# A change to a kernel

A Trainium2 kernel in Tile. Each change is traced through the code before it is run; then its result is given, and at the end why.

## The inputs

From the reference program:

~~~python
D_MODEL = 1024
BATCH = 1
SEQ = 1024
DEPTH = 2
GRID_W = 64
CTX_LEN = 256
W_CONV = D_MODEL
W_LRU = D_MODEL
W_EVEN = W_CONV + W_LRU
N_LRU_HEADS = 8
LRU_HEAD_DIM = W_LRU // N_LRU_HEADS
CONV_WIDTH = 31
CONV_PAD = (15, 15)
SHORT_CONV_WIDTH = 4
SHORT_CONV_PAD = (2, 1)
LRU_C = 8.0
W_POOL = 2 * D_MODEL
POOL_WINDOWS = (2, 4, 8, 16)
N_POOL_GROUPS = len(POOL_WINDOWS)
POOL_GROUP_DIM = W_POOL // N_POOL_GROUPS
N_EVEN = (DEPTH + 1) // 2
N_ODD = DEPTH // 2
RMS_EPS = 1e-6
LN_EPS = 1e-5
kernel_name = "hybrid_conv_rglru_pool_prefix_dit"
_drawn_inputs = setup_inputs
def setup_inputs(seed: int = 0) -> dict:
    key = jax.random.key(seed)
    ks = jax.random.split(key, 32)
    f32 = jnp.float32
    def nrm(k, shape, s):
        return s * jax.random.normal(k, shape, f32)
    ua = jax.random.uniform(ks[20], (N_EVEN, 2, W_LRU), f32, 0.9, 0.999)
    pa = ua ** (1.0 / LRU_C)
    lam = jnp.log(pa) - jnp.log1p(-pa)
    return {
        "x": nrm(ks[0], (BATCH, SEQ, D_MODEL), 1.0),
        "c": nrm(ks[1], (BATCH, D_MODEL), 1.0),
        "ctx": nrm(ks[2], (BATCH, CTX_LEN, D_MODEL), 1.0),
        "c_ctx": nrm(ks[3], (D_MODEL,), 1.0),
        "norm_g": 1.0 + nrm(ks[4], (DEPTH, D_MODEL), 0.1),
        "mod_w": nrm(ks[5], (DEPTH, D_MODEL, 3 * D_MODEL), 0.5 * D_MODEL ** -0.5),
        "mod_b": nrm(ks[6], (DEPTH, 3 * D_MODEL), 0.02),
        "ev_w_in": nrm(ks[7], (N_EVEN, D_MODEL, 3 * W_CONV + 2 * W_LRU), D_MODEL ** -0.5),
        "ev_conv_w": nrm(ks[8], (N_EVEN, CONV_WIDTH, W_CONV), CONV_WIDTH ** -0.5),
        "ev_conv_b": nrm(ks[9], (N_EVEN, W_CONV), 0.02),
        "ev_ln_g": 1.0 + nrm(ks[10], (N_EVEN, W_CONV), 0.1),
        "ev_ln_b": nrm(ks[11], (N_EVEN, W_CONV), 0.02),
        "ev_sconv_w": nrm(ks[12], (N_EVEN, SHORT_CONV_WIDTH, W_LRU), SHORT_CONV_WIDTH ** -0.5),
        "ev_sconv_b": nrm(ks[13], (N_EVEN, W_LRU), 0.02),
        "ev_w_r": nrm(ks[14], (N_EVEN, 2, N_LRU_HEADS, LRU_HEAD_DIM, LRU_HEAD_DIM), LRU_HEAD_DIM ** -0.5),
        "ev_b_r": nrm(ks[15], (N_EVEN, 2, W_LRU), 0.02),
        "ev_w_i": nrm(ks[16], (N_EVEN, 2, N_LRU_HEADS, LRU_HEAD_DIM, LRU_HEAD_DIM), LRU_HEAD_DIM ** -0.5),
        "ev_b_i": nrm(ks[17], (N_EVEN, 2, W_LRU), 0.02),
        "ev_lam": lam,
        "ev_w_out": nrm(ks[18], (N_EVEN, W_EVEN, D_MODEL), W_EVEN ** -0.5),
        "od_w_in": nrm(ks[21], (N_ODD, D_MODEL, 2 * W_POOL), D_MODEL ** -0.5),
        "od_w_grp": nrm(ks[22], (N_ODD, N_POOL_GROUPS, POOL_GROUP_DIM, POOL_GROUP_DIM), POOL_GROUP_DIM ** -0.5),
        "od_scale": 1.0 + nrm(ks[23], (N_ODD, W_POOL), 0.1),
        "od_w_out": nrm(ks[24], (N_ODD, W_POOL, D_MODEL), W_POOL ** -0.5),
        "final_g": 1.0 + nrm(ks[25], (D_MODEL,), 0.1),
    }
def setup_inputs(seed=0):
    import zlib
    import numpy as np
    out = dict(_drawn_inputs(seed))
    spreads = {}
    factors = {'ctx': 9.584,
     'ev_conv_b': 8.0,
     'ev_ln_g': 6.256,
     'ev_ln_b': 32.485,
     'ev_b_r': 51.438,
     'ev_b_i': 25.016,
     'od_scale': 3.492}
    for name, (base, spread) in spreads.items():
        noise = np.random.default_rng([zlib.crc32(name.encode()), seed]).standard_normal(out[name].shape)
        drawn = base * np.exp(spread * noise) if base else spread * noise
        out[name] = __import__('jax').numpy.asarray(drawn.astype(out[name].dtype))
    for name, factor in factors.items():
        out[name] = (out[name] * factor).astype(out[name].dtype)
    return out
~~~

## The kernel

This version passes the check below. Parts that the changes do not touch are left out, as marked.

~~~python
from contextlib import ExitStack
import numpy as np
import concourse.bass as bass
import concourse.tile as tile
from concourse import mybir
from concourse._compat import with_exitstack
F32 = mybir.dt.float32
F32R = mybir.dt.float32r
AF = mybir.ActivationFunctionType
ALU = mybir.AluOpType
PSUM = bass.MemoryType.PSUM
P = 128
S = 1024
C = 256
E = C + S
D = 1024
KT = D // P
# ... lines 18 to 44 left out
def body(ctx, tc, xT, ctxT, cc, ccol, modT, modW, win, gw, wout, wu, grp, wg, wo1, small, edge, ident, outT):
# ... lines 46 to 61 left out
    def xtile(name, dt=F32):
        return xpool.tile([P, S], dt, tag="x", name=name)
# ... lines 64 to 84 left out
    def load(out, src):
        with ExitStack() as lctx:
            if chain[0] is not None:
                lctx.enter_context(tc.issue_after(chain[0].ins))
            d = nc.sync.dma_start(out, src)
            if chain[0] is not None:
                chain[0] = d
    def wload(src, name, eng, n=D, out=None):
        raw = wpool.tile([P, n], F32, tag="wr", name=f"wr_{name}")
        load(raw, src)
# ... lines 95 to 111 left out
        for _ in mm3_steps(ps, w, xs, cols, ks):
# ... lines 113 to 157 left out
    def rstd_cols(acc, name, idD, rpool, wn, marks=None):
        n = acc.shape[-1]
        nt = n // P
        ps, root = banks(f"ms_{name}", wn)
        r = rpool.tile([P, H // P], F32, tag=f"rc_{name}", name=f"rc_{name}")[:, :nt]
        for c in range(nt):
            nc.tensor.matmul(ps[:, c : c + 1], acc[:, c * P : (c + 1) * P], ones[:, 0:1], start=True, stop=True)
        root_done = nc.scalar.activation(r, ps[:, :nt], AF.Sqrt, bias=eps_r)
        if marks is not None:
            marks.append(root_done)
        nc.vector.reciprocal(r, r)
        t = ttile(f"dg_{name}")[:, :n]
        nc.vector.tensor_tensor(out=t.rearrange("p (c t) -> p c t", t=P),
                                in0=idD.unsqueeze(1).to_broadcast([P, nt, P]),
                                in1=r.unsqueeze(2).to_broadcast([P, nt, P]), op=mult)
        nc.tensor.matmul(root[:, :n], ones, t, start=True, stop=True)
        return root[:, :n]
    m0 = base.tile([P, 2, 3 * KT], F32, name="m0")
    a0 = base.tile([P, 2, KT], F32, name="a0")
    m1 = base.tile([P, 1, 3 * KT], F32, name="m1")
    a1 = base.tile([P, 1, KT], F32, name="a1")
    def mod_tile(t, l, m, raw, vecs, junk):
        for i, vec in enumerate(vecs):
            nc.vector.scalar_tensor_tensor(out=junk, in0=raw, scalar=1.0, in1=vec,
                                           op0=mult, op1=mult, accum_out=t[:, i, m : m + 1])
        n = len(vecs)
        v = t[:, :n, m]
        nc.vector.tensor_tensor(out=v, in0=v, in1=col(O_MB + l * 3 * KT + m).to_broadcast([P, n]), op=add)
    def mod_scale(t, a, l, k):
        n = t.shape[1]
        nc.vector.scalar_tensor_tensor(out=a[:, :, k], in0=t[:, :, KT + k], scalar=1.0,
                                       in1=col(O_NG + l * KT + k).to_broadcast([P, n]), op0=add, op1=mult)
    def load_c(i, t, part=slice(0, D)):
        nc.sync.dma_start(t, cc[i, part].partition_broadcast(P))
        nc.scalar.activation(t, t, AF.Silu)
    def fold(g, raw_tile, out_tile, g_tile, w_tile, kps):
        gh, gl = [], []
        raws = []
        for i in range(2):
            raws.append(raw_tile(f"graw_{g}_{i}"))
            load(raws[i], grp[g, i])
        yield
        for i, raw in enumerate(raws):
            th = g_tile(f"gh_{g}_{i}", F32R)
            tl = g_tile(f"gl_{g}_{i}", F32R)
            if g == 3:
                split_small(raw, th, tl)
            else:
                split(raw, th, tl, nc.vector)
            gh += [th[:, 0:H], th[:, H:D]]
            gl += [tl[:, 0:H], tl[:, H:D]]
        yield
        ws = []
        for n, kp in enumerate(kps):
            raw = wr_tile(f"wr_wu_{g}_{kp}")
            load(raw, wu[g, kp])
            ws.append([w_tile[n](f"w{c}_wu_{g}_{kp}", F32R) for c in "hl"])
            split_small(raw, *ws[n])
        yield
        for kp, (wh, wl) in zip(kps, ws):
            for s in range(2):
                ps = psum(f"fold_{g}_{kp}_{s}")
                for i in range(4):
                    kc = slice(i * 2 * P + s * P, i * 2 * P + (s + 1) * P)
                    for w, x in ((wh, gh), (wh, gl), (wl, gh)):
                        on("pe", nc.tensor.matmul, ps, w[:, kc], x[i], start=(i == 0 and w is wh and x is gh),
                           stop=(i == 3 and w is wl))
                        if (s, i, w) != (1, 3, wl):
                            yield
                dst = wfold[g][:, :, 2 * kp : 2 * kp + 2, :]
                o = out_tile(f"fo_{g}_{kp}_{s}")
                nc.scalar.copy(o, ps)
                nc.scalar.dma_start(dst[:, :, s, :].rearrange("m p c -> p m c"),
                                    o.rearrange("p (m c) -> p m c", c=P))
            yield
    def wr_tile(name):
        return wpool.tile([P, D], F32, tag="wr", name=name)
    fo_kept, fold_end, between = [], [None], []
    KP = KT // 2
    def fold_store():
# ... lines 238 to 243 stand in the diff
            raw = (whole_tile if g < 2 else xtile)(f"graw_{g}_{i}")
            load(raw, grp[g, i])
            if g:
                th, tl = g_tile(i)
                split_small(raw, th, tl)
                for t, l in ((th, gh), (tl, gl)):
                    l += [t[:, h] for h in HALF]
            else:
                gs += [raw[:, h] for h in HALF]
                if i == 0:
                    w0 = wpool.tile([P, D], F32, tag="wr", name="wu_0_0")
                    load(w0, wu[0, 0])
            if g == 1:
                yield
        if g != 1:
            yield
        for kp in kps:
            if g == 0:
                w = w0 if kp == 0 else wpool.tile([P, D], F32, tag=("wh", "wl", "wr")[kp - 1], name=f"wu_{g}_{kp}")
                if kp:
# ... lines 264 to 271 stand in the diff
            yield
            ps = [psum(f"fold_{g}_{kp}_{s}") for s in range(2)]
            n = len(parts)
            def part(s, p):
                for i in range(4):
                    kc = slice(i * 2 * P + s * P, i * 2 * P + (s + 1) * P)
                    with ExitStack() as octx:
                        if g == 1 and fold_end[0] is not None:
                            octx.enter_context(tc.issue_after(fold_end[0].ins))
                        mm = nc.tensor.matmul(ps[s], parts[p][0][:, kc], parts[p][1][i], start=(p + i == 0),
                                              stop=(p == n - 1 and i == 3))
                    if g == 1:
                        fold_end[0] = mm
            def result(s):
                dst = wfold[g][:, :, 2 * kp : 2 * kp + 2, :]
# ... lines 287 to 296 stand in the diff
                    if between:
                        between.pop(0)()
                result(s)
                if s == 0 and (g, kp) == (0, KP - 1):
                    yield
            yield
    EVAC = 1000
    cpool = tc.alloc_tile_pool(name="cpool", bufs=1)
    cth = [cpool.tile([P, D], F32R, name=f"cth{i}") for i in range(2)]
    ctl = [cpool.tile([P, D], F32R, name=f"ctl{i}") for i in range(2)]
    cL = cpool.tile([P, D], F32, name="cL")
    hh, hl, ch, cl = [], [], [], []
    with ExitStack() as sctx:
        fpool = sctx.enter_context(tc.tile_pool(name="fpool", bufs=8))
        gpool = sctx.enter_context(tc.tile_pool(name="gpool", bufs=4))
        spool = sctx.enter_context(tc.tile_pool(name="spool", bufs=1))
        sp = sctx.enter_context(tc.tile_pool(name="sp", bufs=1, space=PSUM))
        def fo_tile(name):
            return fpool.tile([P, H], F32, tag="fo", name=name)
        def g_tile(name):
            return gpool.tile([P, D], F32R, tag="g", name=name)
        def g_pair(g):
            return lambda i: (cth[i], ctl[i]) if g == 1 else [g_tile(f"g{n}_{g}_{i}") for n in "hl"]
        def whole_tile(name):
            return gpool.tile([P, D], F32, tag="g", name=name)
        folds = (u for g in range(3) for u in fold_early(g, EARLY[g], fo_tile, g_pair(g), whole_tile))
        def fold_some(n):
            for _ in range(n):
                next(folds, None)
        cps = [sp.tile([P, D], F32, name=f"c_{i}") for i in range(2)]
        cx = [spool.tile([P, D], F32, name=f"cx_{i}") for i in range(2)]
        xs = []
        acc = [atile("ssq0"), atile("ssq1")]
        ssq = psum("ssq")
        accc = spool.tile([P, C], F32, name="ssqc")
        def sumsq(acc_, v, n, first, name, eng):
            if first:
                nc.scalar.activation(acc_[:, :n], v, AF.Square)
            else:
                q = ttile(name)
                nc.scalar.activation(q[:, :n], v, AF.Square)
                eng.tensor_tensor(out=acc_[:, :n], in0=acc_[:, :n], in1=q[:, :n], op=add)
        junk = spool.tile([P, D], F32, name="junk")
        mraw = {}
        def load_mod(m):
            mraw[m] = dtile(f"mod0_{m}")
            load(mraw[m], modT[0, m])
        def factor(k, bias):
            nc.scalar.activation(a0[:, :, k], m0[:, :, KT + k], AF.Identity, scale=col(O_NG + k), bias=bias)
        small_steps = []
        def dots(m, held=False):
            raw = mraw.pop(m)
            for i in range(2):
                nc.vector.scalar_tensor_tensor(out=junk, in0=raw, scalar=1.0, in1=cps[i], op0=mult, op1=mult,
                                               accum_out=m0[:, i, m : m + 1])
            def step():
                with tc.high_priority(offset=EVAC):
                    if m < KT:
                        nc.scalar.activation(m0[:, :, m], m0[:, :, m], AF.Identity, bias=col(O_MB + m))
                    else:
                        factor(m - KT, mbng[:, m - KT : m - KT + 1])
            if held:
                small_steps.append(step)
            else:
                step()
        def modulation(k):
            for m in (k, KT + k):
                load_mod(m)
            for m in (k, KT + k):
                dots(m)
        idx = spool.tile([P, P], F32, name="idx")
        ccv = spool.tile([P, KT, 2], F32, name="ccv")
        rows_raw = {}
        def load_rows(j):
            for q in range(KT // KW):
                rows_raw[j, q] = dtile(f"modw_{j}_{q}")
                load(rows_raw[j, q][:, : KW * KR * P], modW[j, q])
        def mod_rows():
            whole = psum("modr")
            fold_end[0] = spread[0]
# ... lines 377 to 403 left out
        def modulate(k):
            t = xs[k]
            shift = m0[:, 0, k : k + 1]
            for h in range(2):
                nc.vector.scalar_tensor_tensor(out=t[:, HALF[h]], in0=t[:, HALF[h]], scalar=a0[:, 0, k : k + 1],
                                               in1=rx[h], op0=mult, op1=mult)
            th, tl = dtile(f"h0h_{k}", F32R), dtile(f"h0l_{k}", F32R)
            with tc.high_priority(offset=EVAC):
                high_[0] = nc.scalar.activation(th, t, AF.Identity, bias=shift)
            nc.vector.scalar_tensor_tensor(out=tl, in0=t, scalar=shift, in1=th.bitcast(F32), op0=add, op1=sub)
            hh.append(th)
            hl.append(tl)
        squared = [None] * 2
        def x_load(k):
            t = xtile(f"x_{k}")
            load(t, xT[k])
            xs.append(t)
# ... lines 421 to 447 left out
        def ctx_load(i):
            load(cx[i].rearrange("p (k n) -> p k n", n=C), ctxT[4 * i : 4 * i + 4].rearrange("k p n -> p k n"))
            if i == 0:
                csum.append(psum("csum"))
# ... lines 452 to 458 left out
                        nc.scalar.activation(q, v, AF.Square)
                        nc.vector.tensor_tensor(out=csum[0][:, :C] if i + q4 < 4 else accc, in0=csum[0][:, :C], in1=q, op=add)
        csum = []
        def ctx_scale():
            ps, rt = csum[0][:, C : 2 * C], ttile("sq_c")[:, :C]
            nc.tensor.matmul(ps, ones, accc, start=True, stop=True)
            nc.scalar.activation(rt, ps, AF.Sqrt, bias=eps_r)
            nc.vector.reciprocal(accc, rt)
            for k in range(KT):
                i, q4 = k // 4, k % 4
                cs = slice(q4 * C, (q4 + 1) * C)
                v, th, tl = [t[:, cs] for t in (cx[i], cth[i], ctl[i])]
                shift = m0[:, 1, k : k + 1]
                nc.vector.scalar_tensor_tensor(out=v, in0=v, scalar=a0[:, 1, k : k + 1], in1=accc, op0=mult, op1=mult)
                nc.scalar.activation(th, v, AF.Identity, bias=shift)
                nc.vector.scalar_tensor_tensor(out=tl, in0=v, scalar=shift, in1=th.bitcast(F32), op0=add, op1=sub)
                ch.append(th)
                cl.append(tl)
        def x_cols(h):
            n = H // P
            ps = psum(f"ms_x{h}")
            r = spool.tile([P, n], F32, name=f"rc_x{h}")
            for c in range(n):
                squared[1] = nc.tensor.matmul(ps[:, c : c + 1], acc[h][:, c * P : (c + 1) * P], ones[:, 0:1], start=True, stop=True)
            nc.scalar.activation(r, ps[:, :n], AF.Sqrt, bias=eps_r)
            nc.vector.reciprocal(r, r)
            t = ttile(f"dg_x{h}")
            nc.vector.tensor_tensor(out=t.rearrange("p (c t) -> p c t", t=P),
                                    in0=idx.unsqueeze(1).to_broadcast([P, n, P]),
                                    in1=r.unsqueeze(2).to_broadcast([P, n, P]), op=mult)
            return ps, t
        def x_spread(ps, t):
            spread[0] = nc.tensor.matmul(ps, ones, t, start=True, stop=True)
            return ps
        spread = [None]
        mbng = spool.tile([P, KD], F32, name="mbng")
        fold_some(1)
        load_mod(0)
        fold_some(2)
        load(sm[:, NL:], small[:, NL:])
        with tc.high_priority(offset=EVAC):
            decay_rates()
            nc.vector.scalar_tensor_tensor(out=mbng, in0=col(O_MB + KT, KD), scalar=1.0, in1=col(O_NG, KD),
                                           op0=add, op1=mult)
        dots(0, True)
        load_mod(KT)
        dots(KT, True)
        x_load(0)
        fold_some(2)
        x_load(1)
        load_mod(1)
        dots(1, True)
        x_load(2)
        load_mod(KT + 1)
        dots(KT + 1, True)
        x_load(3)
        fold_some(2)
        x_load(4)
        load_mod(2)
        dots(2, True)
        x_load(5)
        x_load(6)
        fold_some(2)
        x_load(7)
        load(ccv, ccol)
        nc.scalar.activation(ccv, ccv, AF.Silu)
        load(idx, ident)
        load_mod(KT + 2)
        dots(KT + 2, True)
        with tc.issue_after(squared[0].ins):
            nc.scalar.activation(a1[:, 0, 0:1], eps_l, AF.Sqrt)
            for step in small_steps:
                step()
        with tc.high_priority(offset=EVAC):
            rx = [x_cols(h) for h in range(2)]
        with tc.issue_after(squared[1].ins):
            fold_some(1)
        load_mod(3)
        dots(3)
        fold_some(1)
# ... lines 539 to 565 stand in the diff
        modulate(6)
        modulate(7)
        fold_some(1)
        fold_some(1)
        wxb = wload(win[3 * KT], "xb0", nc.gpsimd)
        ctx_load(0)
# ... lines 572 to 580 stand in the diff
    pc = ctx.enter_context(tc.tile_pool(name="pc", bufs=1, space=PSUM, reuse_waits="tile"))
    last = {}
    def on(eng, f, *args, **kw):
        with ExitStack() as octx:
            if eng in last:
                octx.enter_context(tc.issue_after(last[eng].ins))
            last[eng] = f(*args, **kw)
        return last[eng]
    def act(*args, **kw):
        return on("act", nc.scalar.activation, *args, **kw)
    def cast(dst, src):
        return on("act", nc.scalar.copy, dst, src)
    def gp(*args, **kw):
        return on("pool", nc.gpsimd.tensor_tensor, *args, **kw)
    def mm3_fixed(ps, w, xs, cols):
        hi, lo = w
        xh, xl = xs
        for k in range(KT):
            kc = slice(k * P, (k + 1) * P)
            on("pe", nc.tensor.matmul, ps, hi[:, kc], xh[k][:, cols], start=(k == 0), stop=False)
            on("pe", nc.tensor.matmul, ps, hi[:, kc], xl[k][:, cols], start=False, stop=False)
            on("pe", nc.tensor.matmul, ps, lo[:, kc], xh[k][:, cols], start=False, stop=(k == KT - 1))
            yield
    def all_of(steps):
        for _ in steps:
            pass
    def raw_load(src, name):
        raw = wpool.tile([P, D], F32, tag="wr", name=f"wr_{name}")
        nc.sync.dma_start(raw, src)
        return raw
    def raw_split(raw, name):
        hi = wpool.tile([P, D], F32R, tag="wh", name=f"wh_{name}")
        lo = wpool.tile([P, D], F32R, tag="wl", name=f"wl_{name}")
        cast(hi, raw)
        gp(out=lo, in0=raw, in1=hi.bitcast(F32), op=sub)
        return hi, lo
    us = []
    NT = 15
    wsum = base.tile([P, KT, NT], F32, name="wsum")
    taps = col(O_CONVW, KT * 31).rearrange("p (j k) -> p j k", k=31)
    nc.vector.tensor_tensor(out=wsum, in0=taps[:, :, 0 : 2 * NT : 2], in1=taps[:, :, 1 : 2 * NT : 2], op=add)
    edges = base.tile([P, KT], F32, name="edges")
    edge_junk = base.tile([P, 8], F32, name="edge_junk")
    lnacc = [atile("lnsum0"), atile("lnsum1")]
    fixed = [True]
    def vec(f, **kw):
        return on("vec", f, **kw) if fixed[0] else f(**kw)
    def tap(acc_, src, w, o, dst=None):
        a, b = max(0, -o), H - max(0, o)
        vec(nc.vector.scalar_tensor_tensor, out=(acc_ if dst is None else dst)[:, a:b], in0=src[:, a + o : b + o],
            scalar=w, in1=acc_[:, a:b], op0=mult, op1=add)
        if dst is not None:
            vec(nc.vector.tensor_copy, out=dst[:, b:], in_=acc_[:, b:])
    def conv(j):
        acc_, late = banks(f"conv{j}", 0)
        ue, uo = us[j][:, 0::2], us[j][:, 1::2]
        ub = uo if j >= NSPREAD else both_sum(j)
        bias, edge_ = col(O_CONVB + j), edges[:, j : j + 1]
        w = lambda k: col(O_CONVW + 31 * j + k)
        both = lambda n: wsum[:, j, n : n + 1] if n < NT else w(30)
        vec(nc.vector.tensor_scalar, out=acc_, in0=ue, scalar1=w(15), scalar2=None, op0=mult)
        yield
        vec(nc.vector.tensor_scalar, out=late, in0=uo, scalar1=w(16), scalar2=None, op0=mult)
        yield
        for n in range(NT + 1):
            if n < NT - 1 and n != 7:
                tap(acc_, ue, w(2 * n + 1), n - 7)
                yield
            if n != 8:
                tap(late, uo, w(2 * n), n - 8)
                yield
        if ub is uo:
            edge_sum(j)
            vec(nc.vector.tensor_tensor, out=uo, in0=uo, in1=ue, op=add)
            yield
        tap(acc_, ue, w(2 * NT - 1), NT - 1 - 7, ue)
        yield
        vec(nc.vector.scalar_tensor_tensor, out=acc_, in0=ub, scalar=both(7), in1=ue, op0=mult, op1=sub)
        yield
        vec(nc.vector.scalar_tensor_tensor, out=ue, in0=ue, scalar=bias, in1=late, op0=add, op1=add)
# ... lines 661 to 709 left out
    with ExitStack() as actx:
# ... lines 711 to 783 left out
        for j in range(KT):
# ... lines 785 to 824 left out
            u = xtile(f"u{j}")
            us.append(u)
# ... lines 827 to 938 left out
    def wquad_begin(src, name, ring):
        raw = []
        for i in range(2):
            r = wpool.tile([P, D], F32, tag="wr", name=f"wr_{name}_{i}")
            loaded[0] = nc.sync.dma_start(r, src[i])
            raw.append(r)
# ... lines 945 to 961 left out
    def wquad(src, name, ring, late=False):
        raw = []
        for i in range(2):
            r = wpool.tile([P, D], F32, tag="wr", name=f"wr_{name}_{i}")
            loaded[0] = nc.sync.dma_start(r, src[i])
            raw.append(r)
# ... lines 968 to 1041 left out
    def gated(n, between):
# ... lines 1043 to 1051 left out
        bh.append(th)
        bl.append(tl)
# ... lines 1054 to 1103 left out
    def ln_add(j, h):
        if j > 0:
            vec(nc.vector.tensor_tensor, out=lnacc[h][:, :H] if j == KT - 1 else lnsq[h],
                in0=lnsq[h], in1=lsq.pop((j, h)), op=add)
# ... lines 1108 to 1235 left out
    for i in range(KH):
# ... lines 1237 to 1257 left out
        for name, v in zip(BOPS[4:], (t3, b22, t4)):
            kept[name].append(v)
# ... lines 1260 to 1266 left out
    for name in BOPS[4:]:
        operand(ya, name, dtile, "ya")
        for i in range(KH):
            splits.append(lambda i=i, name=name: split_op(ya, name, i, kept[name][i]))
# ... lines 1271 to 1284 left out
    def norm_cols(h, mm):
        if h:
            nps.append(banks("ms_n1", 0))
# ... lines 1288 to 1296 left out
        nps[h].append(r)
        if h:
            norm_diag(h)
    def norm_diag(h):
        r = nps[h].pop()
# ... lines 1302 to 1305 left out
        nps[h].append(t)
# ... lines 1307 to 1313 left out
    def woa(m, w, ahead):
        for q in range(2):
            x1[m + q] = xtile(f"x1_{m + q}")
# ... lines 1317 to 1333 left out
    fold2 = fold(2, wr_tile, vtile, d2tile, [wring_tile] * 2, (2, 3))
# ... lines 1335 to 1344 left out
        for _ in range(n):
# ... lines 1346 to 1371 left out
        for _ in range(2):
# ... lines 1373 to 1390 left out
        for _ in f:
# ... lines 1392 to 1402 left out
    for i in range(KH):
# ... lines 1404 to 1413 left out
        blocks.append((b11, b21, b22, t3))
# ... lines 1415 to 1475 left out
    def y_operand(ops, part, name, raw_tile, alloc):
        hi, lo = [], []
        for q in range(2):
# ... lines 1479 to 1481 left out
            hi.append(alloc(f"y{part}_{name}h{q}", F32R))
            lo.append(alloc(f"y{part}_{name}l{q}", F32R))
# ... lines 1484 to 1508 left out
    for m in range(0, NK, 2):
        wv = wv0 if m == 0 else v_weights(m, ring_x)
        if m == 0:
            for i in range(4):
# ... lines 1513 to 1516 left out
                vps.append(vp)
# ... lines 1518 to 1557 left out
        if m == NK - 2:
            y_operands(0, iter([dtile] + [xtile] * (4 - 1)), BOPS[:4])
# ... lines 1560 to 1563 left out
        if m == NK - 2:
            with tc.issue_after(silu[0].ins):
                y_operands(0, iter([xtile] * 7), BOPS[4:])
# ... lines 1567 to 1587 left out
    for m in range(0, KT, 2):
# ... lines 1589 to 1605 left out
        def nxt():
# ... lines 1607 to 1610 left out
            y_operands(1, iter([xtile]), BOPS[3:4])
            return w
        if m == KT - 2:
            with tc.issue_after(loaded[0].ins):
                y_operands(1, iter([xtile] * 2), BOPS[1:3])
        w = quad(w, f"wo0_{m}", yops[0], put, nxt)
        if m == 2:
            with tc.issue_after(loaded[0].ins):
                y_operands(1, iter([xtile]), BOPS[:1], lambda name, dt: xtile(name, dt))
    def x2_load(m):
        with tc.issue_after(loaded[0].ins):
            for k in (m, m + 1):
                x1[k] = (xtile if k < KH else dtile)(f"x2_{k}")
# ... lines 1624 to 1739 left out
    wb, _, _ = last_half0(m, wa, ahead)
# ... lines 1741 to 1759 left out
        for _ in range(n):
# ... lines 1761 to 1788 left out
    for _ in out0:
# ... lines 1790 to 1804 left out
    for _ in range(3):
        next(out1)
    dg2 = fin_diag(*sums2)
    for _ in out1:
# ... lines 1809 to 1811 left out
    for _ in fin_out(second, root2, rr2, 2, GAINED):
        pass
def layout(i):
# ... lines 1815 to 1836 left out
    wu = od_in[:, : 2 * D]
    wu = wu.reshape(4, 2 * P, 4, 4, P).transpose(2, 0, 4, 3, 1)
    wu = wu.reshape(4, 4, P, 4 * 2 * P)
# ... lines 1840 to 1858 left out
    return {
# ... lines 1860 to 1869 left out
        "wu": f(wu),
# ... lines 1871 to 1877 left out
def kernel(**inputs):
# ... lines 1879 to 1882 left out
    for name, a in arrays.items():
        args.append(nc.dram_tensor(name, a.shape, mybir.dt.from_np(a.dtype), kind="ExternalInput").ap())
    args.append(nc.dram_tensor("outT", (KT, P, S), F32, kind="ExternalOutput").ap())
# ... lines 1886 to 1890 left out
~~~

## The check

Each version is built for the chip and then run in the instruction-level simulator with its race detector on. The run must end, and the outputs must be finite and agree with the reference within bounds. A version can fail by a data race, a semaphore race, a deadlock, NaN or inf, wrong values, a read of memory that it has not written, or a refusal by the build. The simulator fills memory that was never written with NaN and refuses most reads of bytes that still belong to an earlier tile. Tile gives a tile its slot at its first write; tiles of one tag take their slots in the order in which the code first writes them, while other ready work may be reordered; a deadlock over slots is found when the kernel is built.

## Change 1, to the kernel above

~~~diff
--- before.py
+++ after.py
@@ -238,6 +238,10 @@
         for _ in range(2):
             load(*fo_kept.pop(0))
     EARLY = ((0, 1, 2, 3), (0, 1, 2, 3), (0, 1))
+    wraw = {}
+    def load_wu(kp):
+        wraw[kp] = wr_tile(f"wu_1_{kp}")
+        load(wraw[kp], wu[1, kp])
     def fold_early(g, kps, out_tile, g_tile, whole_tile):
         gs, gh, gl = [], [], []
         for i in range(2):
@@ -264,8 +268,13 @@
                     load(w, wu[g, kp])
                 parts = ((w, gs),)
             else:
-                w = (wr_tile if g < 2 else xtile)(f"wu_{g}_{kp}")
-                load(w, wu[g, kp])
+                if g == 1 and kp not in wraw:
+                    load_wu(kp)
+                if g == 1:
+                    w = wraw.pop(kp)
+                else:
+                    w = xtile(f"wu_{g}_{kp}")
+                    load(w, wu[g, kp])
                 wh, wl = [wpool.tile([P, D], F32R, tag=t, name=f"{t}_wu_{g}_{kp}") for t in ("wh", "wl")]
                 split_small(w, wh, wl)
                 parts = ((wh, gh), (wh, gl), (wl, gh))
@@ -287,10 +296,7 @@
                 o = out_tile(f"fo_{g}_{kp}_{s}")
                 nc.scalar.copy(o, ps[s])
                 ends_ = dst[:, :, s, :].rearrange("m p c -> p m c"), o.rearrange("p (m c) -> p m c", c=P)
-                if g:
-                    nc.sync.dma_start(*ends_)
-                else:
-                    fo_kept.append(ends_)
+                fo_kept.append(ends_)
             for s in range(2):
                 for p in range(n):
                     part(s, p)
@@ -539,27 +545,34 @@
         with tc.high_priority(offset=EVAC):
             rx = [x_spread(*r) for r in rx]
         load_rows(1)
-        fold_some(1)
-        fold_some(1)
+        fold_some(2)
         load_rows(0)
+        load_mod(KT + 3)
+        load_mod(4)
+        load_wu(1)
+        load_mod(KT + 4)
+        fold_store()
+        modulate(0)
+        modulate(1)
         mod_rows()
         fold_some(1)
-        load_mod(KT + 3)
+        load_mod(5)
+        load_wu(2)
+        load_mod(KT + 5)
+        modulate(2)
         dots(KT + 3)
-        modulate(0)
-        modulate(1)
-        modulate(2)
-        load_mod(4)
         dots(4)
         fold_some(1)
-        load_mod(KT + 4)
         dots(KT + 4)
+        fold_store()
+        load_wu(3)
         fold_some(1)
         modulate(3)
-        fold_store()
-        modulation(5)
+        dots(5)
+        dots(KT + 5)
         modulate(4)
         fold_some(1)
+        fold_store()
         fold_some(1)
         fold_store()
         modulate(5)
@@ -572,9 +585,13 @@
         ctx_load(1)
         nc.scalar.copy(cL, cps[0])
         fold_store()
+        fold_store()
         fold_some(3)
         fold_store()
         fold_some(2)
+        fold_store()
+        fold_store()
+        fold_store()
         with tc.high_priority(offset=EVAC):
             ctx_scale()
         chain[0] = None
~~~

### Trace

1. The diff, hunk by hunk.
   - Hunk 1 adds the dict `wraw` and `load_wu(kp)`, which takes a `wr`-tagged [P, D] F32 tile and loads `wu[1, kp]`.
   - Hunk 2 makes `fold_early` with g == 1 take its raw weight from `wraw`, loading it there if it is missing; g == 2 still uses `xtile`.
   - Hunk 3 puts every `fold_early` result on `fo_kept`. Before, g >= 1 was stored at once by `nc.sync.dma_start`.
   - Hunk 4 reorders the schedule: `load_mod`, `load_wu`, `fold_store`, `modulate`, `mod_rows`, `dots`. It touches tags `wr` and `fo`, the `dtile` tiles and the `m0`/`a0` columns.
   - Hunk 5 adds four `fold_store()` calls after `ctx_load(1)`, one before `fold_some(3)` and three after `fold_some(2)`.

2. Yields of `fold_early`. For g = 0 there is one after the raw loads, two per kp, and one extra at (0, 3) after s = 0, giving 10. For g = 1 there is one per i and two per kp, giving 10. For g = 2 it is 1 + 2*2 = 5. The total is 25. Results fall at next 3, 5, 7, 9 (one), 10 (one) for g = 0, then at 14, 16, 18, 20 for g = 1, then at 23 and 25 for g = 2.

3. Position before hunk 4. The calls are 1, 2, 2, 2, 2, 1, 1, which makes 11 nexts. At 10, `fo_kept` holds 8 entries. Next 11 has loaded and split `graw_1_0`. `fold_some(2)` reaches 13: next 12 splits `graw_1_1`, and next 13 calls `load_wu(0)` (0 is not in `wraw`), pops it and splits it.

4. Does `fo_kept.pop(0)` ever meet an empty list, or are results left unstored?
   - First `fold_store`: 8 to 6. Next 14: 8. Second store: 6. Next 16: 8.
   - Next 17, third store: 6. Next 18: 8. Fourth store: 6.
   - Nexts 19 and 20: 8. Two stores after `cL`: 4. `fold_some(3)` reaches 23: 6. Store: 4. `fold_some(2)` reaches 25: 6. Three stores: 0.

   Ten calls of two make 20, and results are 8 + 8 + 4 = 20. No pop is empty and no DRAM block of `wfold` stays unwritten.

5. Slots of `fo`, `bufs=8`. Tile 9 (g = 1, kp 0, s = 0) needs the slot of tile 1. Its store is in the first `fold_store`, before next 14 in code. Tiles 11 and 12 at next 16 need tiles 3 and 4, in the second store, which precedes. Tiles 13 and 14 at 18 need 5 and 6, third store, precedes. Tiles 15 and 16 at 20 need 7 and 8, fourth store, precedes. Tiles 17 and 18 at 23 need 9 and 10, fifth store, just before `fold_some(3)`. Tiles 19 and 20 at 25 need 11 and 12, sixth store. At most eight are held, and each needed release is earlier in the code.

6. Could a store now in the load chain block a load that it needs? `load` puts each sync DMA behind `chain[0]`. The fifth store waits for the copies of g = 1, kp 0, whose operands are `graw_1_*` and `wu_1_0`, both earlier in the chain. The seventh holds kp 2, whose `wu_1_2` came from `load_wu(2)`, far earlier. The ninth and tenth hold g = 2, whose `graw_2_*` and `wu_2_*` loads come at nexts 21, 22 and 24, before those calls. No store waits for a later link, so the chain has no cycle through a store.

7. Is every `wraw` key there when popped? Next 15 pops 1, after `load_wu(1)`. Next 17 pops 2, after `load_wu(2)`. `load_wu(3)` stands before next 16, and 19 pops 3. Each is loaded once, because the test `kp not in wraw` is false. The bytes come from the DMA of `wu[1, kp]` under the same tile that `split_small` reads.

8. Slots of `wr`. The buffer count of `wpool` is in left-out lines. First-write order is `wu_1_0`, `wu_1_1`, `wu_1_2`, `wu_1_3`, `wr_xb0`. `load_wu(1)` follows the split of `wu_1_0` in code. `load_wu(2)` precedes the split of `wu_1_1` (next 15), so two are wanted at once. With one slot, would that be a cycle? The split of `wu_1_1` needs its own raw (earlier in the chain) and `wh`/`wl` slots freed by the kp 0 matmuls of next 14. Those matmuls need nothing loaded after `load_wu(2)`, and their results need the first stores, which are earlier. The split can run while the DMA waits. `load_wu(3)` stands likewise against the split of `wu_1_2` at 17, which needs the kp 1 matmuls at 16; their results need `fo` slots from the second store, before `load_wu(3)`. No cycle at either count.

9. `dots(m)` pops `mraw[m]`. KT+3, 4 and KT+4 are loaded before `fold_store`, and 5 and KT+5 after next 14; each `dots` is later and each key is popped once. `modulation(5)` is gone, and `dots(5)` with `dots(KT + 5)` replaces it.

10. Are `m0` and `a0` columns written before each `modulate`? `modulate(0)`, `(1)` and `(2)` use columns whose `dots` were held and run through `small_steps` before hunk 4, KT+2 included. `modulate(3)` has `dots(3)` and `dots(KT + 3)` before it. `modulate(4)` has 4 and KT+4. `modulate(5)` has 5 and KT+5. Columns 6 and 7 are not produced by a printed `dots`; `mod_rows` still precedes `modulate(6)`. `rx` is set before all of them.

11. `dtile` slots. The count is not printed. All 16 `h0h`/`h0l` tiles are appended to `hh`/`hl` for later use. Before `mod_rows` the new order asks for two sets of `KT // KW` row tiles, three mod tiles and four `h0` tiles. Suppose that exceeds the pool: a later `h0` or mod tile waits for row tiles to be read by `mod_rows`. Its row loads come earlier in the chain, before `load_mod(KT + 3)`, and `ccv` is loaded too. The body of `mod_rows` is left out, but its inputs by name are earlier loads. After it, five mod tiles and six `h0` tiles (11) stand at `modulate(2)`, and the following `dots` need only those mod tiles. No printed line closes a cycle.

12. PSUM. `modr` is still requested after `rx` and before the fold banks of next 14, because `fold_some(2)` up to 13 requests none. `fold_end[0] = spread[0]` still happens before next 14, so the first g = 1 matmul has its issue edge. `csum` keeps its place. The first-write order of the banks is unchanged. Operands keep their engines: the stores are SBUF to DRAM on sync with F32 on both sides, no cast.

13. Delayed stores and the end of the scope. The last three `fold_store` calls come before `ctx_scale()` and `chain[0] = None`, inside the `sctx` block, so the `fo` tiles are read before `fpool` closes. All DRAM writes to `wfold` still precede in code the later phases that could read it. The Trainium skill's DMA page ("DMA: Bandwidth & Descriptors") says a dependent DMA needs the earlier one's completion semaphore, and here those waits are generated from the traced accesses, whose order still has writes first.

14. Weighing. Counts of results, stores and keys all balance, and each slot release traced comes earlier in the code or is free of the waiting load. The riskiest access is the copy into the ninth `fo` tile at next 14, closed by the `fold_store()` placed before `modulate(0)`. The residual risk is the `dtile` pressure ahead of the unseen body of `mod_rows`. The forecast is a pass.

Verdict before the run: it passes the check (chance of passing: 84 in 100).

### Result

The version passed the check.

## Why change 1 passed

A near version produced NaN or inf:

~~~text
NonfiniteError: wfold2_80 has 32768 nan elements, 25%
~~~

From that version to this one:

~~~diff
--- before.py
+++ after.py
@@ -553,4 +553,6 @@
         load_mod(KT + 4)
         fold_store()
+        modulate(0)
+        modulate(1)
         mod_rows()
         fold_some(1)
@@ -558,8 +560,6 @@
         load_wu(2)
         load_mod(KT + 5)
+        modulate(2)
         dots(KT + 3)
-        modulate(0)
-        modulate(1)
-        modulate(2)
         dots(4)
         fold_some(1)
@@ -590,4 +590,5 @@
         fold_store()
         fold_some(2)
+        fold_store()
         fold_store()
         fold_store()
~~~

The easiest place to break is the drain of `fo_kept`. Change 1 puts every `fold_early` result on that list and drops the direct `nc.sync.dma_start(*ends_)` for g = 1 and 2. Such a result reaches DRAM only if some `fold_store()` pops it, and each call pops two.

The results are 8 for g = 0, 8 for g = 1 and 4 for the early part of g = 2, so 20. The printed schedule has ten `fold_store()` calls: four among the reordered lines, two after `nc.scalar.copy(cL, cps[0])`, one after `fold_some(3)` and three after `fold_some(2)`. Ten times two is 20, and the list ends empty.

The near version has one call fewer after `fold_some(2)`, so 18 stores. The list is popped from the front, so the two left over are the last made: g = 2, kp = 1, s = 0 and 1. Their target is `wfold[g][:, :, 2 * kp : 2 * kp + 2, :]`, two of the eight P-wide blocks of a 128 by 1024 slice.

That is 2 * 128 * 128 = 32768 elements, 25% of 131072, as the message on `wfold2_80` says. Never-written memory is NaN by the check's rule. The moved `modulate` calls leave every store and result in place, so they do not explain the message. The rule that decides this comes from the code: pops must equal results.

On a chip. No chip run of this version is shown, and a pass in the simulator leaves that open.

The trace in hindsight. The forecast was right. Step 4 decided it, with its running count ending at 0, ten calls against 20 results; the near version's message confirms that count from the other side. Step 5 closed the order of the `fo` slots, and step 6 the place of the stores in the load chain.

Steps 8, 10 and 11 rested on left-out lines: the `wpool` and `dtile` buffer counts, and the body of `mod_rows`, which was taken to supply columns 6 and 7. The pass settles these doubts for the simulator: the build found no slot deadlock, and the early `modulate(0)` and `modulate(1)` gave no wrong value.

To carry over. When a change moves direct stores onto a deferred list, count the results appended against the entries popped by all drain calls before the scope ends, and check that each drain comes earlier in the code than the reuse of its slot or does not wait for it.
